# A change to a kernel

A Trainium2 kernel in raw Bass. Each change is traced through the code before it is run; then its result is given, and at the end why.

## The inputs

From the reference program:

~~~python
D_MODEL = 2048
BATCH = 1
SEQ = 512
DEPTH = 1
DEC_BATCH = 1
DEC_SEQ = 32
PAST_LEN = 512
CHUNK = 64
CONV_DIM = D_MODEL // 2
CONV_WIDTH = 31
GLA_HEADS = 4
GLA_DK = D_MODEL // 16
GLA_DV = D_MODEL // 8
GLA_RANK = 16
GLA_TAU = 16.0
QK_DIM = GLA_HEADS * GLA_DK
V_DIM = GLA_HEADS * GLA_DV
IN_COLS = 2 * CONV_DIM + 2 * QK_DIM + 2 * V_DIM + GLA_RANK
PEER_HEADS = 8
PEER_NKEYS = 128
PEER_TOPK = 16
PEER_DKEY = 256
PEER_BLOCK = 128
N_EXPERTS = PEER_NKEYS * PEER_NKEYS
LN_EPS = 1e-5
ALPHA = (2.0 * DEPTH) ** 0.25
BETA = (8.0 * DEPTH) ** -0.25
kernel_name = 'hymba_conformer_gla_peer_stream'
_drawn_inputs = setup_inputs
def setup_inputs(seed: int = 0) -> dict:
    key = jax.random.key(seed)
    ks = jax.random.split(key, 24)
    nrm = lambda i, shape, s: jax.random.normal(ks[i], shape, jnp.float32) * s
    dsc = D_MODEL ** -0.5
    w_in = jnp.concatenate([
        nrm(0, (DEPTH, D_MODEL, CONV_DIM), dsc * BETA),
        nrm(1, (DEPTH, D_MODEL, CONV_DIM), dsc),
        nrm(2, (DEPTH, D_MODEL, 2 * QK_DIM), dsc),
        nrm(3, (DEPTH, D_MODEL, V_DIM), dsc * BETA),
        nrm(4, (DEPTH, D_MODEL, V_DIM + GLA_RANK), dsc),
    ], axis=-1)
    return {
        'x_prompt': nrm(5, (BATCH, SEQ, D_MODEL), 1.0),
        'x_sample': nrm(6, (DEC_BATCH, DEC_SEQ, D_MODEL), 1.0),
        'state_conv': nrm(7, (DEPTH, DEC_BATCH, CONV_WIDTH - 1, CONV_DIM), 0.5),
        'state_gla': nrm(8, (DEPTH, DEC_BATCH, GLA_HEADS, GLA_DK, GLA_DV), 0.5),
        'w_in': w_in,
        'conv_w': nrm(9, (DEPTH, CONV_WIDTH, CONV_DIM), CONV_WIDTH ** -0.5),
        'conv_b': nrm(10, (DEPTH, CONV_DIM), 0.02),
        'conv_ln_g': 1.0 + nrm(11, (DEPTH, CONV_DIM), 0.02),
        'conv_ln_b': nrm(12, (DEPTH, CONV_DIM), 0.02),
        'gla_gate_w': nrm(13, (DEPTH, GLA_RANK, QK_DIM), GLA_RANK ** -0.5),
        'gla_gate_b': 1.0 + nrm(14, (DEPTH, QK_DIM), 0.1),
        'gla_norm_g': 1.0 + nrm(15, (DEPTH, V_DIM), 0.02),
        'w_out': nrm(16, (DEPTH, D_MODEL, D_MODEL), dsc * BETA),
        'ln1_g': 1.0 + nrm(17, (DEPTH, D_MODEL), 0.02),
        'ln1_b': nrm(18, (DEPTH, D_MODEL), 0.02),
        'peer_w_query': nrm(19, (DEPTH, D_MODEL, PEER_HEADS * PEER_DKEY), dsc),
        'peer_sub_keys': nrm(20, (DEPTH, PEER_HEADS, 2, PEER_NKEYS, PEER_DKEY // 2), (PEER_DKEY // 2) ** -0.5),
        'peer_u': nrm(21, (DEPTH, N_EXPERTS, D_MODEL), dsc),
        'peer_v': nrm(22, (DEPTH, N_EXPERTS, D_MODEL), BETA),
        'ln2_g': 1.0 + nrm(23, (DEPTH, D_MODEL), 0.02),
        'ln2_b': jax.random.normal(jax.random.fold_in(key, 99), (DEPTH, D_MODEL), jnp.float32) * 0.02,
    }
def setup_inputs(seed=0):
    import zlib
    import numpy as np
    out = dict(_drawn_inputs(seed))
    spreads = {}
    factors = {'conv_ln_g': 3.089,
     'conv_ln_b': 3.152,
     'gla_norm_g': 3.164,
     'ln2_g': 2.882,
     'ln2_b': 2.846}
    for name, (base, spread) in spreads.items():
        noise = np.random.default_rng([zlib.crc32(name.encode()), seed]).standard_normal(out[name].shape)
        drawn = base * np.exp(spread * noise) if base else spread * noise
        out[name] = __import__('jax').numpy.asarray(drawn.astype(out[name].dtype))
    for name, factor in factors.items():
        out[name] = (out[name] * factor).astype(out[name].dtype)
    return out
~~~

## The kernel

This version passes the check below. Parts that the changes do not touch are left out, as marked.

~~~python
from contextlib import ExitStack
import numpy as np
import concourse.bass as bass
from concourse import mybir
from concourse.alu_op_type import AluOpType as ALU
F32 = mybir.dt.float32
F32R = mybir.dt.float32r
BF16 = mybir.dt.bfloat16
U32 = mybir.dt.uint32
I32 = mybir.dt.int32
ACT = mybir.ActivationFunctionType
AX = mybir.AxisListType.X
P = 128
TP, TS = 512, 32
T = TP + TS
TH = T // 2
D = 2048
KT = D // P
# ... lines 19 to 21 left out
EXT = NPAD + TP + NPAD + TS
YL = EXT - NPAD
HEADS, DK, DV, RANK = 4, 128, 256, 16
TAU = 16.0
CH = 64
NC = TP // CH
PH, NKEY, TOPK = 8, 128, 16
TT = 5
# ... lines 30 to 47 stand in the diff
NP = (NKEY - KU) // 2
HK = KT // 2
def n_op(kind, i):
    if kind == 4:
        return 7 * i + 8 if i + 1 < NP else 7 * i + 6
# ... lines 53 to 63 left out
assert NOPS == 7 * NP and 2 * KU % 16 == 0 and NP % 2 == 0
class Counts:
# ... lines 66 to 73 left out
    def inc(self, ins, sem):
        ins.then_inc(sem, 1)
        self.base[sem.name] = self.base.get(sem.name, 0) + 1
    def done(self, ins, sem):
        self.inc(ins, sem)
        self.eng.wait_ge(sem, self.value(sem))
    def lag(self, ins, sem):
        self.inc(ins, sem)
# ... lines 82 to 86 left out
class _Loop:
# ... lines 88 to 92 left out
        self.before = dict(self.c.base)
        self.c.loops.append((reg, self.per))
        return reg
    def __exit__(self, *e):
        self.c.loops.pop()
        if e[0] is None:
            for name in set(self.c.base) | set(self.per):
                got = self.c.base.get(name, 0) - self.before.get(name, 0)
                assert got == self.per.get(name, 0), (name, got, self.per.get(name, 0))
                self.c.base[name] = self.before.get(name, 0) + self.n * got
        return self.fori.__exit__(*e)
def program(nc, xT, w_in, w_f, w_out, w_q, u_t, v_t, conv_state, conv_w, conv_vec, gla_state,
# ... lines 105 to 107 left out
    with ctx:
        lo0 = -(-nc.sbuf_base // 32) * 32
        def at(name, shape, dt, off):
            return nc.alloc_sbuf_tensor_at(name, shape, dt, offset=lo0 + off)
        def sem(name):
            return ctx.enter_context(nc.semaphore(name))
        ROW = T * 4
        X0, X1 = 0, KT * ROW
        M0, M1 = 2 * KT * ROW, 3 * KT * ROW
        R0 = 4 * KT * ROW
        TILE = KT * P * 4
        C0 = R0 + 6 * TILE
        S0 = C0 + 2656
        xh = at("xh", [P, KT, T], F32R, X0)
        xl = at("xl", [P, KT, T], F32R, X1)
        r1 = at("r1", [P, KT, T], F32, X0)
        mh = at("mh", [P, KT, T], F32R, M0)
        ml = at("ml", [P, KT, T], F32R, M1)
        x_raw = at("x_raw", [P, KT, T], F32, M0)
# ... lines 127 to 129 left out
        ident = at("ident", [P, P], F32, C0)
# ... lines 131 to 137 left out
        z = at("z", [P, 6, T], F32, M0)
        bcum = at("bcum", [P, T], F32, M0 + 6 * ROW)
        keep = at("keep", [P, T], F32, M0 + 7 * ROW)
# ... lines 141 to 143 left out
        qe = [at(f"qe{u}", [P, T], F32, M0 + (14 + u) * ROW) for u in range(2)]
        ke = [at(f"ke{u}", [P, T], F32, M1 + (14 + u) * ROW) for u in range(2)]
        masks = at("masks", [CH, 7, CH], F32, S0)
        gw = at("gw", [RANK, HEADS, P], F32, S0 + 1792)
        flr = at("flr", [RANK, T], F32, S0 + 3840)
        vN = at("vN", [CH, NC + 1, DV], F32, S0 + 6016)
        scT = at("scT", [CH, NC + 1, CH], F32, S0 + 15232)
        dist1 = at("dist1", [P, T], F32, S0 + 17536)
        s_new = at("s_new", [P, DV], F32, S0 + 19712)
        cwt = at("cwt", [P, CT, CW], F32, S0 + 20768)
        dist = [dist0, dist1]
        stmp = at("stmp", [CH, NC + 1, CH], F32, M1 + 9216)
        hf = at("hf", [P, CT, T], F32, M1 + CT * ROW)
        E0 = M0 + CT * ROW
        ext = at("ext", [P, 2, EXT], F32, E0)
        csum1 = at("csum1", [P, T], F32, E0 + 2 * EXT * 4)
        csum2 = at("csum2", [P, T], F32, E0 + 2 * EXT * 4 + ROW)
        E1 = E0 + 2 * EXT * 4 + 2 * ROW
        cst = at("cst", [P, CT, NPAD], F32, E1)
        cpo = at("cpo", [P, 2, CT, NPAD], F32, E1 + CT * NPAD * 4)
        assert E1 + 3 * CT * NPAD * 4 <= M0 + 14 * ROW
        F0 = M1 + CT * ROW
# ... lines 166 to 169 left out
        sum1 = at("sum1", [P, T], F32, S0 + 9344)
        sum2 = at("sum2", [P, T], F32, S0 + 11520)
        sq = at("sq", [P, T], F32, S0 + 13696)
        tmp = [at(f"tmp{u}", [P, T], F32, S0 + 15872 + u * ROW) for u in range(2)]
        NX = 8
        x2t = [at(f"x2t{u}", [P, T], F32, S0 + u * ROW) for u in range(NX)]
        SC = 4
        qT = at("qT", [P, 2, T], F32, M0)
        skT = at("skT", [P, 2 * PH, P], F32, M0 + 2 * ROW)
        o = M1
        sc = at("sc", [P, SC, TT, P], F32, o); o += SC * TT * P * 4
# ... lines 181 to 185 left out
        si = at("si", [P, 2, TT, 16], U32, o); o += 640
        sif = at("sif", [P, 2, TT, 16], F32, o); o += 640
        bs = at("bs", [P, TT, 16], F32, o); o += 320
        pos = at("pos", [P, TT, 16], U32, o); o += 320
        pab = at("pab", [P, 2, TT, 16], U32, o); o += 640
        pabf = at("pabf", [P, 2, TT, 16], F32, o); o += 640
        assert o <= M1 + KT * ROW, o - M1
        picks = at("picks", [P, 3, TT, PH, 16], F32, S0)
        gsum = at("gsum", [P, TT * PH], F32, S0 + 7680)
        ROWD = TD * 4
# ... lines 196 to 231 stand in the diff
        XT = HK * TH * 4
        t1h, t1l, t2h = [at(n, [P, HK, TH], F32R, M0 + 4 * ROW + j * XT) for j, n in enumerate(("t1h", "t1l", "t2h"))]
        t2l, t4h, t4l = [at(n, [P, HK, TH], F32R, M1 + j * XT) for j, n in enumerate(("t2l", "t4h", "t4l"))]
        xt_raw = at("xt_raw", [P, HK, TH], F32, M1 + 3 * XT)
        wraw2 = at("wraw2", [P, KT, P], F32, M1 + 3 * XT)
        assert 4 * ROW + 3 * XT == KT * ROW and 4 * XT == KT * ROW
        ps = ctx.enter_context(nc.psum_tensor("ps", [P, 8, 512], F32))
        x_in = [sem(f"x_in{i}") for i in range(4)]
# ... lines 240 to 245 left out
        dve, act = sem("dve_step"), sem("act_step")
# ... lines 247 to 268 left out
        q_out, s_mm, s_out, topk_s, gd_s, ge_s, picks_s = (
# ... lines 270 to 274 left out
        g_in = [sem(f"g_pair{q}_in") for q in range(EG // 2)]
        h_in = [sem(f"h_pair{q}_in") for q in range(EG // 2)]
        h_out, w_s, y_add = sem("gelu_out"), sem("w_ready"), sem("y_added")
# ... lines 278 to 283 left out
        wp_s, wh_s = sem("w_product"), sem("w_hi")
# ... lines 285 to 288 left out
        ids_s, rows_in, dlo, slot_s, y_sp_s, y_turn, y_sp_u = (
            sem("slot_ids"), sem("v_rows_laid"), sem("w_lo_split_dve"), sem("slot_added"),
            sem("slots_done"), sem("slots_turned"), sem("turned_used"))
        sh_in = [sem(f"slot_h_in{b}") for b in range(ALL // HB)]
# ... lines 293 to 297 left out
        g_rows = g_flat.rearrange("(g j e t) -> g j e t", j=P, e=EG, t=TD)
        v_rows = nc.dram_tensor("v_rows", (NKEY * P, D), F32, kind="Internal").ap()
        x2_dram = nc.dram_tensor("x2_scratch", (P, KT, T), F32, kind="Internal").ap()
        h_flat = h_dram.rearrange("n p u t -> (n p u t)")
        h_slots = h_flat[0:NKEY * P * SD]
        h_slot = h_slots.rearrange("(n u p t) -> n p u t", u=2, p=P, t=SD)
        h_elem = h_slots.rearrange("(a o) -> a o", o=1)
        h_dense = h_flat[NKEY * P * SD:].rearrange("(g p n u t) -> g n p u t", g=NG, p=P, u=2, t=TD)
        h_group = h_flat[NKEY * P * SD:].rearrange("(g p q) -> g p q", g=NG, p=P)
# ... lines 307 to 309 left out
        assert BLK * HEADS == A_OUT and 2 * HEADS == CT
        A_V = A_U + KU
        D0 = A_V
        halves = [slice(h * TH, (h + 1) * TH) for h in range(2)]
# ... lines 314 to 318 left out
        chunks = [(c, c * CH, CH) for c in range(NC)] + [(NC, TP, TS)]
        def parts(a):
            return a.rearrange("p (h t) -> p h t", h=2)
        def zr(u):
            return ps[:, 2 * u:2 * u + 2, 0:TH]
        def yr(u):
            return ps[:, 4 + 2 * u:6 + 2 * u, 0:TH]
        def yd(u, d):
            return ps[:, 4 + 2 * u + d, 0:TD]
        KEEP = {0: 0, 1: 1, 2: 3}
        TURN = 2
        def f(ap):
            return ap.bitcast(F32)
        def raw(t, half):
            w = (wraw[:, 1], wraw[:, 0], wraw2[:])[t % 3]
            return w[:, half * HK:(half + 1) * HK]
        def op_part(w, q):
            return w[:, q // 2, (q % 2) * HK:(q % 2 + 1) * HK]
        def x_part(a, c, h):
            return a[:, c * HK:(c + 1) * HK, halves[h]]
        op_temp = ps[:, 6:8, :].rearrange("p b (k c) -> p (b k) c", c=P)
        def op_src(kind, i):
            return {1: lambda: raw(2 * i, 0), 2: lambda: raw(2 * i, 1), 3: lambda: raw(2 * i, 1),
                    4: lambda: raw(2 * i + 1, 1), 5: lambda: op_temp, 6: lambda: op_temp,
                    7: lambda: raw(2 * i + 1, 0)}[kind]()
        def bank(kind):
# ... lines 345 to 350 stand in the diff
            def load(dst, src, s):
                sp.dma_start(dst, src).then_inc(s, 16)
            def tile(src, u):
                load(wraw[:, u], src, w_in_s[u])
            def pairs(w):
# ... lines 356 to 362 left out
            for dst, src in ((ident, ident_in), (iota, iota_in), (cvec, conv_vec), (gb, gate_b), (ng, norm_g),
# ... lines 364 to 389 left out
            def v_rows_in(g, m):
                for d in range(2):
                    to = v_dst[g, m, d] if isinstance(g, int) else v_dst[bass.ds(g, 1), m, d].rearrange("o j e c -> (o j) e c")
                    fr = v_src[g, m, d] if isinstance(g, int) else v_src[bass.ds(g, 1), m, d].rearrange("o j e c -> (o j) e c")
                    load(to, fr, rows_in)
# ... lines 395 to 411 left out
            def g_pair(g, q):
                a = g_rows[g] if isinstance(g, int) else g_rows[bass.ds(g, 1)].rearrange("o j e t -> (o j) e t")
                load(gt[:, 2 * q:2 * q + 2], a[:, 2 * q:2 * q + 2], g_in[q])
            def h_pair(g, q):
                a = h_dense[g, q] if isinstance(g, int) else h_dense[bass.ds(g, 1), q].rearrange("o p u t -> (o p) u t")
                load(hg[:, 2 * q:2 * q + 2], a, h_in[q])
# ... lines 418 to 420 left out
            def used(g, q):
                sp.wait_ge(wp_s, g * EG + (2 * q + 2))
# ... lines 423 to 432 left out
            def acc_load(j):
                load(acc[:, 4 * j:4 * j + 4], x2_dram[:, 4 * j:4 * j + 4], acc_in[j])
# ... lines 435 to 466 left out
            with sp.Fori(1, NG - 2) as g:
                v_group_in(g)
            v_group_in(NG - 2, True)
            for m in range(EG):
                v_tile_in(NG - 1, m)
            for k in range(0, KT, 2):
                sp.wait_ge(n2_out, k + 2)
                sp.dma_start(y_out[:, k:k + 2], acc[:, k:k + 2]).then_inc(y_st, 16)
            sp.wait_ge(y_st, 16 * (KT // 2))
        @block.gpsimd
        def _(pool):
            nc.gpsimd.memset(ones[:], 1.0).then_inc(ones_set, 1)
            def lo(n, u, freed):
# ... lines 480 to 482 left out
                nc.gpsimd.tensor_tensor(wl[:, u], wraw[:, u], f(wh[:, u]), ALU.subtract).then_inc(wlo, 1)
# ... lines 484 to 490 left out
            for c in range(CT):
                pool.wait_ge(mixh_s, c + 3)
                nc.gpsimd.tensor_tensor(ml[:, c], yf[:, c], f(mh[:, c]), ALU.subtract).then_inc(mixc_s, 1)
# ... lines 494 to 497 left out
            for k in range(KT):
                pool.wait_ge(x2h_s, k + 1)
                nc.gpsimd.tensor_tensor(xl[:, k], x2t[k % NX][:], f(xh[:, k]), ALU.subtract).then_inc(x2_s, 1)
            lo_pairs(A_Q // 2 + 1, D0 // 2)
            def column(a, x, s):
                return a[:, s:s + 1] if s < SLOTS else x[:, s - SLOTS:s - SLOTS + 1]
            def v_gather(s):
                if s >= 3:
                    pool.wait_ge(slot_s, s - 2)
                nc.gpsimd.indirect_dma_start(
                    gath[s % 3][:], None, v_rows,
                    bass.IndirectOffsetOnAxis(ap=column(s_ids, x_ids, s), axis=0)).then_inc(sv_in[s % 3], 16)
            def h_gather(s):
                nc.gpsimd.indirect_dma_start(
# ... lines 512 to 520 stand in the diff
            pool.wait_ge(pk_s, 16 * 3 * NB)
            def put(idx, gate):
                nc.gpsimd.indirect_dma_start(
                    g_elem, bass.IndirectOffsetOnAxis(ap=idx, axis=0), gate, None,
                    compute_op=ALU.add).then_inc(g_put, 16)
            for h in range(PH):
                if h:
                    pool.wait_ge(g_put, 16 * PUTS * h)
# ... lines 529 to 546 stand in the diff
                pool.wait_ge(n2_pool, 2 * i + 1)
                nc.gpsimd.tensor_tensor(acc[:, k], acc[:, k], fsum2[:], ALU.mult).then_inc(n2_pool, 1)
        @block.tensor
        def _(pe):
            mat = nc.tensor.matmul
            def job(u, n, ah, al, out, waits, first_k=None, ks=range(KT), begin=True, end=True, split=None):
# ... lines 553 to 557 left out
                for k in ks:
                    if first_k:
                        first_k(k)
                    for w, m in ((wh, ah), (wh, al), (wl, ah)):
                        for h in range(2):
                            ins = mat(out[:, h], w[:, u, k], m[:, k, halves[h]],
# ... lines 564 to 568 left out
            for k in range(KT):
                if k % 4 == 0:
                    pe.wait_ge(x_in[k // 4], 16)
                for h in range(2):
                    ins = mat(ps[0:RANK, 4 + h, 0:TH], wf_raw[:, k], x_raw[:, k, halves[h]],
                              start=(k == 0), stop=(k == KT - 1))
            ins.then_inc(f_mm, 1)
            def mean_mm(s1, s2, b, wait, value, done):
                pe.wait_ge(wait, value)
                for j, s in enumerate((s1, s2)):
                    for i in range(2):
                        ins = mat(ps[:, b + 2 * j + i, 0:TH], ones[:], s[:, halves[i]], start=True, stop=True)
# ... lines 581 to 597 left out
            def gla(h):
# ... lines 599 to 603 left out
                for i in range(2):
                    ins = mat(ps[:, 4 + i, 0:TH], gw[:, h], flr[:, halves[i]], start=True, stop=True)
# ... lines 606 to 608 left out
                for l in range(7):
# ... lines 610 to 618 left out
                    for c, t0, n in chunks:
# ... lines 620 to 622 left out
                        ins = mat(ps[0:n, bank, col:col + n], a[:, t0:t0 + n], m[:, t0:t0 + n],
# ... lines 624 to 628 left out
                for c in range(NC):
                    for v in range(2):
                        col = (c % 2) * DV + v * P
                        ins = nc.tensor.transpose(ps[0:CH, 4 + c // 2, col:col + P],
                                                  z[:, 2 + v, c * CH:(c + 1) * CH], ident[:])
# ... lines 634 to 654 left out
                mat(ps[:, 4, 0:DV], kdN[0:TS, NC], vN[0:TS, NC], start=True, stop=True).then_inc(p_mm, 1)
# ... lines 656 to 708 left out
            def key_scores(u, n):
                pe.wait_ge(q_out, n + 1)
                if not (isinstance(n, int) and n < 2):
                    pe.wait_ge(s_out, n - 1)
# ... lines 713 to 734 left out
            def product(kind, ready, waits, bh, bl, q):
# ... lines 736 to 739 left out
                for k in range(HK):
                    for w, m in ((ah, bh), (ah, bl), (al, bh)):
                        ins = mat(bank(kind), w[:, k], m[:, k], start=(k == 0 and w is ah and m is bh),
                                  stop=(k == HK - 1 and w is al))
# ... lines 744 to 760 left out
            pe.wait_ge(s_out, NQ)
# ... lines 762 to 765 left out
            def v_products(v, u, d, e, out, begin, end):
                for w, m in ((wh, Wh[v]), (wh, Wl[v]), (wl, Wh[v])):
                    ins = mat(out, w[:, u, d * EG + e], m[:, e],
                              start=(begin and e == 0 and w is wh and m is Wh[v]),
                              stop=(end and e == EG - 1 and w is wl))
                return ins
            def v_out(i, u, d):
                k = 2 * u + d if isinstance(i, int) and i == 0 else None
                return (ps[:, KEEP[k], 0:TD], True) if k in KEEP else (yd(u, d), False)
            def v_tile(g, v, i, u):
                pe.wait_ge(dlo, (g * EG + (A_V + u + 1 - D0)) + i * 2)
                pe.wait_ge(w_s, g * EG + EG)
                for d in range(2):
                    pe.wait_ge(y_add, g * KT + (i * 4 + (2 * u + d + 1)))
                    out, kept = v_out(i, u, d)
                    for e in range(EG):
                        ins = v_products(v, u, d, e, out, not kept or (isinstance(g, int) and g == 0),
                                         not kept or (isinstance(g, int) and g == NG - 1))
                    ins.then_inc(mm, 1)
            def v_tiles(g, v, i0):
                with pe.Fori(i0, EG // 2) as i:
                    for u in range(2):
                        v_tile(g, v, i, u)
            def v_group(g, v):
                for u in range(2):
                    v_tile(g, v, 0, u)
                v_tiles(g, v, 1)
# ... lines 793 to 795 left out
            for e in range(EG):
                pe.wait_ge(w_s, e + 1)
# ... lines 798 to 801 left out
            v_tile(0, 0, 0, 1)
            v_tiles(0, 0, 1)
            v_group(1, 1)
            with pe.Fori(1, NG // 2 - 1) as g:
                for v in range(2):
                    v_group(g * 2 + v, v)
            pe.wait_ge(blk_sum, 7 * NP)
            pe.wait_ge(y_sp_s, 1)
            for m in range(EG):
                v_tile(NG - 2, 0, m // 2, m % 2)
                if m < 4:
                    if m:
                        pe.wait_ge(y_sp_u, m)
                    for j in range(4):
                        k = 4 * m + j
                        ins = nc.tensor.transpose(ps[:, TURN, j * P:(j + 1) * P], y_sp[:, k * P:(k + 1) * P], ident[:])
# ... lines 818 to 827 stand in the diff
            C = Counts(a)
            go = nc.scalar.activation
            def hi(n, u, freed):
                a.wait_ge(w_in_s[u], n * 8 + (16 - 8 * u))
                if freed is not None:
                    a.wait_ge(mm, freed)
                go(wh[:, u], wraw[:, u], ACT.Copy).then_inc(whi, 1)
            a.sem_inc(h_out, 2)
            for i in range(4):
                a.wait_ge(x_in[i], 16)
                go(xh[:, 4 * i:4 * i + 4], x_raw[:, 4 * i:4 * i + 4], ACT.Copy).then_inc(x_hi, 1)
# ... lines 839 to 841 left out
            go(parts(flr[:]), ps[0:RANK, 4:6, 0:TH], ACT.Copy).then_inc(f_out, 1)
# ... lines 843 to 858 left out
            def conv_gate(c):
# ... lines 860 to 863 left out
                go(ext[:, e, NPAD:NPAD + TH], ps[:, 2, 0:TH], ACT.Sigmoid)
                go(ext[:, e, NPAD + TH:e_state], ps[:, 3, 0:TP - TH], ACT.Sigmoid)
                go(ext[:, e, e_sample:EXT], ps[:, 3, TP - TH:TH], ACT.Sigmoid).then_inc(sg_s, 1)
# ... lines 867 to 876 left out
            def evict(h, j):
# ... lines 878 to 883 left out
                go(parts(z[:, j]), zr(j % 2), ACT.Silu if j >= 4 else ACT.Copy,
# ... lines 885 to 890 left out
            def gla(h):
# ... lines 892 to 917 left out
                go(vN[:, 0:NC].rearrange("p (b c) v -> p b (c v)", c=2), ps[0:CH, 4:8, :], ACT.Copy).then_inc(vt_out, 1)
                a.wait_ge(vt_mm, 2 * h + 2)
                go(vN[0:TS, NC], ps[0:TS, 4, 0:DV], ACT.Copy).then_inc(vt_out, 1)
                a.wait_ge(kt_mm, h + 1)
                go(kdN[:, 0:NC].rearrange("p (b c) v -> p b (c v)", c=4), ps[0:CH, 4:6, :], ACT.Copy)
                go(kdN[0:TS, NC], ps[0:TS, 6, 0:P], ACT.Copy).then_inc(kt_out, 1)
# ... lines 924 to 935 left out
                for v in range(2):
                    go(z[:, 2 + v, 0:TP], ps[:, 4 + v, :], ACT.Copy)
                    go(ke[v][:, 0:TP], ps[:, 4 + v, :], ACT.Square)
                go(z[:, 2:4, TP:T], ps[:, 6, 0:2 * TS].rearrange("p (v t) -> p v t", v=2), ACT.Copy)
                for v in range(2):
                    ins = go(ke[v][:, TP:T], ps[:, 6, v * TS:(v + 1) * TS], ACT.Square)
                ins.then_inc(o_out, 1)
                if not nxt:
# ... lines 944 to 947 left out
                    for i in range(2):
                        r = slice(i * CT // 2, (i + 1) * CT // 2)
# ... lines 950 to 961 left out
            for i in range(2):
                a.wait_ge(hf_in, 16)
                go(mh[:, CT + 4 * i:CT + 4 * i + 4], hf[:, 4 * i:4 * i + 4], ACT.Copy).then_inc(mixh_s, 1)
            for c in range(CT + 1):
# ... lines 966 to 969 left out
                if c:
                    a.wait_ge(ysilu_s, c)
                    go(mh[:, c - 1], yf[:, c - 1], ACT.Copy).then_inc(mixh_s, 1)
# ... lines 973 to 985 left out
            for k in range(KT + 1):
# ... lines 987 to 990 left out
                if k:
                    a.wait_ge(x2a_s, k)
                    go(xh[:, k - 1], x2t[(k - 1) % NX][:], ACT.Copy).then_inc(x2h_s, 1)
            a.wait_ge(sc_set, 1)
            def q_evict(u, n, hi_next):
# ... lines 996 to 998 left out
                go(parts(qT[:, u]), zr(u), ACT.Copy).then_inc(q_out, 1)
                if hi_next:
                    hi(n + (A_Q + 2), u, None)
            def score_evict(n, slot, first=False):
                a.wait_ge(s_mm, n + 1)
# ... lines 1004 to 1010 stand in the diff
                    score_evict(n - 1, n - 1, True)
            with a.Fori(1, NQ // SC - 1) as i:
                for j in range(SC):
                    q_evict(j % 2, i * SC + j, True)
                    score_evict(i * SC + (j - 1), (j - 1) % SC)
# ... lines 1016 to 1024 left out
            def h_store(p):
                g, n, b = p // 4, p % 4, p % 2
                a.dma_start(h_dense[g, n], hb[:, b, :, 0:TD]).then_inc(h_st[b], 16)
                a.dma_start(h_slot[p], hb[:, b, :, TD:T]).then_inc(h_st[b], 16)
            def x_sum_hi(to, n):
                a.wait_ge(xt_s, n)
                go(to, xt_raw[:], ACT.Copy).then_inc(xt_hi, 1)
            def op_round(kind, i):
# ... lines 1033 to 1042 left out
                go(op_part(wh, q), op_src(kind, i), ACT.Copy).then_inc(op_hi, 1)
# ... lines 1044 to 1048 left out
            for n in range(KU):
# ... lines 1050 to 1062 left out
                if n == 13:
                    a.wait_ge(gd_s, 1)
                    go(picks[:, 0], picks[:, 0], ACT.Exp).then_inc(ge_s, 1)
# ... lines 1066 to 1071 left out
            for i in range(NP):
# ... lines 1073 to 1075 left out
                go(hblk(i, 0, 0), bank(1), ACT.Copy).then_inc(part_s, 1)
# ... lines 1077 to 1088 left out
            for e in range(EG):
                a.wait_ge(wp_s, e + 1)
                go(Wh[0][:, e], wt[e % 2][:], ACT.Copy).then_inc(wh_s, 1)
                if e == 3:
                    a.wait_ge(prod, NOPS)
                    hi(A_V + 1, 1, None)
            pair_out(NP - 1)
# ... lines 1096 to 1102 stand in the diff
                    if 3 <= m < 7:
                        w_round(g, v, [2 * (m - 3), 2 * (m - 3) + 1])
            with a.Fori(0, (NG - 2) // 2) as i:
                for v in range(2):
                    v_rounds(i * 2 + v, 1 - v)
            v_rounds(NG - 2, 1)
            for m in range(EG):
                n = (NG - 1) * EG + m
                if m + 2 < EG:
                    hi(A_V + n + 2, m % 2, A_V + 2 * n + 2)
                for k in (2 * m, 2 * m + 1):
                    a.wait_ge(y_add, AHEAD + (NG - 1) * KT + k + 1)
                    if k >= 2:
                        a.wait_ge(n2_used, k - 1)
                    go(fsq[k % 2][:], acc[:, k], ACT.Square).then_inc(n2_sq, 1)
            root_to_psum(fsum2, HEADS + 2)
            go(fsum2[:], fsum2[:], ACT.Sqrt).then_inc(root_s, 1)
            for k in range(KT):
# ... lines 1121 to 1124 left out
                go(acc[:, k], acc[:, k], ACT.Identity, scale=lvec[:, 2, k:k + 1],
# ... lines 1126 to 1129 left out
            a.wait_ge(g_zero, 16 * 2 * NG)
# ... lines 1131 to 1133 left out
        def _(v_):
            C = Counts(v_)
            tt_, ts_, stt_, cp = (nc.vector.tensor_tensor, nc.vector.tensor_scalar,
# ... lines 1137 to 1143 left out
            for i in range(4):
                s = slice(4 * i, 4 * i + 4)
                v_.wait_ge(x_hi, i + 1)
                C.inc(tt_(xl[:, s], x_raw[:, s], f(xh[:, s]), ALU.subtract), x_lo)
# ... lines 1148 to 1158 left out
            def gla(h):
                q, k, c1 = z[:, 0], z[:, 1], 2 * h + 1
                v_.wait_ge(gz_ra, h + 1)
                C.done(ts_(parts(bcum[:]), yr(0), gb[:, h:h + 1], 0.0, ALU.add, ALU.min), gz_rd)
# ... lines 1163 to 1166 left out
                C.done(tt_(ke[0][:], bcum[:], qe[0][:], ALU.subtract), dve)
                C.done(nc.vector.tensor_tensor_scan(bcum[:], keep[:], ke[0][:], 0.0, ALU.mult, ALU.add), dve)
                def distances(l):
# ... lines 1170 to 1172 left out
                    tt_(d[:, :, 0], mid, b[:, :, 0], ALU.subtract)
                    C.done(tt_(d[:, :, 1], b[:, :, 1], mid, ALU.subtract), dist_s)
                def take_scores(l):
# ... lines 1176 to 1184 left out
                    C.done(tt_(dst[0:TS, NC, 0:TS], ps[0:TS, b + 1, 0:TS], masks[0:TS, l, 0:TS], ALU.mult), sc_out)
                    ins = tt_(scT[:, 0:NC], scT[:, 0:NC], stmp[:, 0:NC], ALU.add)
                    if l > 1:
                        ins = tt_(scT[0:TS, NC, 0:TS], scT[0:TS, NC, 0:TS], stmp[0:TS, NC, 0:TS], ALU.add)
# ... lines 1189 to 1246 left out
                for v in range(2):
                    j = 2 * h + v
                    to = hf[:, j] if h == HEADS - 1 else z[:, 2 + v]
# ... lines 1250 to 1333 left out
            C.done(nc.vector.memset(sc[:], 0.0), sc_set)
            v_.wait_ge(rmean_mm, 1)
            norm_stats(D, sum1, sum2, tmp[0], yr)
            v_.wait_ge(g_zero, 16 * 2 * NG)
            for k0 in range(0, KT, 2):
                for k in (k0, k0 + 1):
# ... lines 1340 to 1342 left out
                    C.inc(stt_(parts(x2t[k % NX][:]), yr(0), -1.0 / D, parts(r1[:, k]), ALU.mult, ALU.add), dve)
                for k in (k0, k0 + 1):
                    v_.wait_ge(dve, C.value(dve) - (k == k0))
                    C.inc(tt_(parts(x2t[k % NX][:]), parts(x2t[k % NX][:]), yr(1), ALU.mult), x2n_s)
            LOWEST = -3.0e38
            def top16(vals, work, best, num, used):
                for tt in range(TT):
                    ins = nc.vector.max(best[:, tt, 0:8], vals[:, tt])
                C.done(ins, dve)
                for tt in range(TT):
                    nc.vector.max_index(num[:, tt, 0:8], best[:, tt, 0:8], vals[:, tt])
                    ins = nc.vector.match_replace(work[:, tt], best[:, tt, 0:8], vals[:, tt], LOWEST)
                C.done(ins, used)
                for tt in range(TT):
                    ins = nc.vector.max(best[:, tt, 8:16], work[:, tt])
                C.done(ins, dve)
                for tt in range(TT):
                    ins = nc.vector.max_index(num[:, tt, 8:16], best[:, tt, 8:16], work[:, tt])
# ... lines 1361 to 1363 left out
            for h in range(PH):
                for p in range(2):
                    v_.wait_ge(s_out, 2 * h + p + 1)
                    top16(sc[:, (2 * h + p) % SC], scw, sv[:, p], si[:, p], topk_s)
# ... lines 1368 to 1372 left out
                cp(picks[:, 0, :, h], bs[:])
                ts_(pab[:, 0], pos[:], 4, None, ALU.logical_shift_right)
                C.done(ts_(pab[:, 1], pos[:], 15, None, ALU.bitwise_and), dve)
# ... lines 1376 to 1378 left out
                for p in range(2):
# ... lines 1380 to 1382 left out
                    C.done(nc.vector.tensor_reduce(picks[:, 1 + p, :, h], oh[:], AX, ALU.add), dve)
            g2 = picks[:, 0].rearrange("p t h k -> p (t h) k")
            C.done(cp(gsum[:], g2[:, :, 0]), dve)
            gs_b = gsum[:].unsqueeze(2).to_broadcast([P, TT * PH, 16])
            C.done(tt_(g2, g2, gs_b, ALU.subtract), gd_s)
            v_.wait_ge(x2_s, KT)
            def x_sum(first, then, n):
                C.done(tt_(xt_raw[:], *first, ALU.subtract), dve)
# ... lines 1391 to 1395 left out
            def x_sum_lo(to, hi, n):
                v_.wait_ge(xt_hi, n)
                C.done(tt_(to, xt_raw[:], f(hi), ALU.subtract), xt_lo)
            def xb(a, c, h):
                return f(x_part(a, c, h))
            x_sum((xb(xh, 0, 1), xb(xh, 0, 0)), ((xb(xl, 0, 1), ALU.add), (xb(xl, 0, 0), ALU.subtract)), 1)
# ... lines 1402 to 1406 left out
            x_sum((xb(xh, 1, 1), xb(xh, 0, 1)), ((xb(xl, 1, 1), ALU.add), (xb(xl, 0, 1), ALU.subtract)), 4)
# ... lines 1408 to 1411 left out
            def sparse(a):
                return picks[:, a, SPARSE].rearrange("p h k -> p (h k)")
            C.done(tt_(s_h[:], ident[:], iota[:], ALU.mult), dve)
            C.done(nc.vector.tensor_reduce(s_tok[:], s_h[:], AX, ALU.add), dve)
            cp(s_gate[:], sparse(0))
# ... lines 1417 to 1434 stand in the diff
            C.done(ts_(g_idx[:], g_idx[:], EG - 1, None, ALU.bitwise_and), dve)
            C.done(cp(g_col[0][:], g_idx[:]), dve)
            C.done(ts_(g_col[0][:], g_col[0][:], float(TD - P * TD), None, ALU.mult), dve)
            C.done(stt_(g_col[1][:], flat(1), float(P * TD), g_col[0][:], ALU.mult, ALU.add), dve)
            C.done(stt_(g_col[0][:], flat(2), float(EG * TD), g_col[1][:], ALU.mult, ALU.add), dve)
            for tt in G_TILES:
                ins = ts_(g_col[1][:, tt], g_col[0][:, tt], s_tok[:], float(TOPK_TILES[tt][0]), ALU.add, ALU.add)
            C.done(ins, dve)
            for tt in G_TILES:
                ins = cp(g_idx[:, tt], g_col[1][:, tt])
            C.done(ins, g_ids)
            def op_low(kind, i, n):
                v_.wait_ge(op_hi, n + 1)
                q = op_slot(kind, i)
                C.inc(tt_(op_part(wl, q), op_src(kind, i), f(op_part(wh, q)), ALU.subtract), op_lo)
            def op_low_of(kind, i):
                op_low(kind, i, n_op(kind, i))
            def sum1_of(i):
                t = 2 * i + 1
                v_.wait_ge(pair_in[t % 3], 16 * (t // 3 + 1))
                C.inc(tt_(op_temp, raw(t, 0), raw(t, 1), ALU.add), op_sum)
            def sum2_of(i):
                C.inc(tt_(op_temp, op_temp, raw(2 * i, 0), ALU.subtract), op_sum)
            def sum4_of(i):
                C.inc(tt_(raw(2 * i, 1), raw(2 * i, 1), op_temp, ALU.subtract), op_sum)
            def sum3_of(i):
                C.inc(tt_(raw(2 * i + 1, 0), raw(2 * i, 0), raw(2 * i + 1, 0), ALU.subtract), op_sum)
            def block(kind, i, to, src):
# ... lines 1463 to 1465 left out
                C.done(tt_(hblk(i, *to), hblk(i, *src), bank(kind), ALU.add), blk_sum)
# ... lines 1467 to 1492 left out
                block(5, i, (1, 1), (1, 0))
                if i + 1 < NP:
                    op_low_of(4, i)
                    op_low_of(5, i + 1)
                    sum2_of(i + 1)
# ... lines 1498 to 1513 stand in the diff
                    C.base[y_add.name] += 1
                    return
                v_.wait_ge(mm, A_V + 2 * n + d + 1)
                k = 2 * (n % EG) + d
                a_ = acc[:, k, 0:TD]
                if k in KEEP:
                    C.done(stt_(a_, a_, ALPHA, ps[:, KEEP[k], 0:TD], ALU.mult, ALU.add), y_add)
                elif n < EG:
                    v_.wait_ge(acc_in[k // 4], 16)
                    C.done(stt_(a_, a_, ALPHA, yd(n % 2, d), ALU.mult, ALU.add), y_add)
                else:
                    C.done(tt_(a_, a_, yd(n % 2, d), ALU.add), y_add)
            def v_lo_split(n):
                v_.wait_ge(whi, A_V + n + 1)
                v_.wait_ge(mm, A_V + 2 * n - 2)
                C.inc(tt_(wl[:, n % 2], wraw[:, n % 2], f(wh[:, n % 2]), ALU.subtract), dlo)
            def slot(s):
                if s % HB == 0:
                    v_.wait_ge(sh_in[s // HB], 16 * HB)
                    if s < SLOTS:
# ... lines 1534 to 1540 stand in the diff
                    C.inc(ts_(y[:], gath[s % 3][:], w, None, ALU.mult), slot_s)
                else:
                    v_.wait_ge(slot_s, s)
                    C.inc(stt_(y[:], gath[s % 3][:], w, y[:], ALU.mult, ALU.add), slot_s)
            def w_lo(e):
                v_.wait_ge(wh_s, e + 1)
                C.inc(tt_(Wl[0][:, e], wt[e % 2][:], f(Wh[0][:, e]), ALU.subtract), w_s)
            for e in range(EG):
                if e % 2 == 0:
                    v_.wait_ge(g_in[e // 2], 16)
                    v_.wait_ge(h_in[e // 2], 16)
                if e >= 2:
                    v_.wait_ge(w_s, e - 1)
                C.inc(tt_(wt[e % 2][:], hg[:, e], gt[:, e], ALU.mult), wp_s)
                if e == 1:
                    v_lo_first(0)
                if e:
                    w_lo(e - 1)
            w_lo(EG - 1)
# ... lines 1560 to 1569 stand in the diff
                if n == (NG - 2) * EG:
                    v_.wait_ge(slot_s, SLOTS)
                    v_.sem_inc(y_sp_s, 1)
                if n > (NG - 2) * EG and m <= 4:
                    v_.wait_ge(y_turn, m)
                    a_ = acc[:, 4 * m - 4:4 * m, T - P:T]
                    C.inc(stt_(a_, a_, ALPHA, ps[:, TURN].rearrange("p (k t) -> p k t", k=4), ALU.mult, ALU.add),
# ... lines 1577 to 1584 stand in the diff
                for s in todo[:1]:
                    slot(s)
                v_lo_split(n + 2)
                for s in todo[1:]:
# ... lines 1589 to 1601 stand in the diff
                v_.wait_ge(n2_sq, k + 1)
                C.done(tt_(fsum2[:], fsum2[:], fsq[k % 2][:], ALU.add), n2_used)
            v_.sem_inc(n2_st, 1)
            v_.wait_ge(n2_mm, 1)
            norm_stats(D, fsum1, fsum2, fsq[0], yr)
            for k in range(KT):
                if k not in POOL_K:
                    a_ = parts(acc[:, k])
                    C.done(stt_(a_, yr(0), -1.0 / D, a_, ALU.mult, ALU.add), dve)
                    C.inc(tt_(a_, a_, yr(1), ALU.mult), n2_dve)
# ... lines 1612 to 1620 left out
def kernel(x_prompt, x_sample, state_conv, state_gla, w_in, conv_w, conv_b, conv_ln_g, conv_ln_b,
# ... lines 1622 to 1637 left out
    pv = np.asarray(peer_v)[0].reshape(NG, EG, P, EG, 2, P).transpose(0, 3, 2, 4, 1, 5)
    ins = {
# ... lines 1640 to 1645 left out
        "v_t": np.ascontiguousarray(pv).reshape(NG * EG, P, KT, P),
# ... lines 1647 to 1656 left out
        "ident": np.eye(P, dtype=np.float32),
# ... lines 1658 to 1671 left out
    y = np.asarray(r["out_y"]).transpose(2, 1, 0).reshape(T, D)
# ... lines 1673 to 1678 left out
~~~

## The check

Each version is built for the chip and then run in the instruction-level simulator with its race detector on. The run must end, and the outputs must be finite and agree with the reference within bounds. A version can fail by a data race, a semaphore race, a deadlock, NaN or inf, wrong values, a read of memory that it has not written, or a refusal by the build. The simulator fills memory that was never written with NaN and refuses most reads of bytes that still belong to an earlier tile.

## Change 1, to the kernel above

~~~diff
--- before.py
+++ after.py
@@ -30,18 +30,19 @@
 EG = 8
 NG = NKEY // EG
 GC = 32
-TD = 384
+TD = 352
 SD = T - TD
 NGC = TD // GC
 SLOTS = PH * TOPK
-NB = P // TS
+XB = SD - P
+NB = P // XB
 XSLOTS = SLOTS // NB
 ALL = SLOTS + XSLOTS
 HB = 32
 EPS = 1e-5
 ALPHA = 2.0 ** 0.25
 AHEAD = 4
-TOPK_TILES = ((0, P), (P, P), (2 * P, P), (T - P, P), (TD, TS))
+TOPK_TILES = ((0, P), (P, P), (2 * P, P), (T - P, P), (TD, XB))
 SPARSE, REST = 3, 4
 LEVELS = (32, 16, 8, 4, 2, 1)
 KU = 16
@@ -196,36 +197,36 @@
         g_col = [at(f"g_col{i}", [P, TT, P], dt, S0 + 7840 + i * TT * P * 4) for i, dt in enumerate((F32, F32, U32))]
         g_idx = g_col.pop()
         x_ids = at("x_ids", [P, XSLOTS], U32, S0 + 15520)
-        x_hid = at("x_hid", [P, XSLOTS], U32, S0 + 15648)
-        x_gate = at("x_gate", [P, XSLOTS], F32, S0 + 15776)
-        r_ids = at("r_ids", [TS, SLOTS], U32, S0 + 15904)
-        r_hid = at("r_hid", [TS, SLOTS], U32, S0 + 16416)
-        x_h = at("x_h", [P, XSLOTS], F32, S0 + 16928)
-        x_w = at("x_w", [P, XSLOTS], F32, S0 + 17056)
-        r_f = at("r_f", [TS, SLOTS], F32, S0 + 17184)
-        fold = at("fold", [P, TS], F32, S0 + 17696)
+        x_hid = at("x_hid", [P, XSLOTS], U32, S0 + 15776)
+        x_gate = at("x_gate", [P, XSLOTS], F32, S0 + 16032)
+        r_ids = at("r_ids", [XB, SLOTS], U32, S0 + 16288)
+        r_hid = at("r_hid", [XB, SLOTS], U32, S0 + 16800)
+        x_h = at("x_h", [P, XSLOTS], F32, S0 + 17312)
+        x_w = at("x_w", [P, XSLOTS], F32, S0 + 17568)
+        r_f = at("r_f", [XB, SLOTS], F32, S0 + 17824)
+        fold = at("fold", [P, XB], F32, S0 + 18336)
         zeros = at("zeros", [P, 4, TD], F32, S0)
-        s_ids = at("s_ids", [P, SLOTS], U32, S0 + 17824)
-        s_hid = at("s_hid", [P, SLOTS], U32, S0 + 18336)
-        s_gate = at("s_gate", [P, SLOTS], F32, S0 + 18848)
-        s_h = at("s_h", [P, SLOTS], F32, S0 + 19360)
-        s_w = at("s_w", [P, SLOTS], F32, S0 + 19872)
-        s_tok = at("s_tok", [P, 1], F32, S0 + 20384)
+        s_ids = at("s_ids", [P, SLOTS], U32, S0 + 18592)
+        s_hid = at("s_hid", [P, SLOTS], U32, S0 + 19104)
+        s_gate = at("s_gate", [P, SLOTS], F32, S0 + 19616)
+        s_h = at("s_h", [P, SLOTS], F32, S0 + 20128)
+        s_w = at("s_w", [P, SLOTS], F32, S0 + 20640)
+        s_tok = at("s_tok", [P, 1], F32, S0 + 21152)
         hb = at("hb", [P, 2, 2, T], F32, M0)
         Wh = [at(f"Wh{v}", [P, EG, TD], F32R, X0 + v * 2 * EG * ROWD) for v in range(2)]
         Wl = [at(f"Wl{v}", [P, EG, TD], F32R, X0 + v * 2 * EG * ROWD + EG * ROWD) for v in range(2)]
         G0 = X0 + 4 * EG * ROWD
         gath = [at(f"gath{v}", [P, D], F32, G0 + v * D * 4) for v in range(3)]
         y_x = at("y_x", [P, D], F32, G0 + 3 * D * 4)
-        HG = G0 + 4 * D * 4
-        assert M0 + 4 * ROW <= HG and HG + EG * ROWD <= M0 + 4 * ROW + 2 * HK * TH * 4
+        HG = M0 + 4 * ROW
+        assert G0 + 4 * D * 4 <= HG and HG + EG * ROWD <= M0 + 4 * ROW + 2 * HK * TH * 4
         y_sp = at("y_sp", [P, D], F32, HG + EG * ROWD)
         assert HG + EG * ROWD + D * 4 <= M1
         acc = at("acc", [P, KT, T], F32, M1)
         gt = at("gt", [P, EG, TD], F32, S0)
         hg = at("hg", [P, EG, TD], F32, HG)
-        wt = [at(f"wt{v}", [P, TD], F32, S0 + EG * ROWD + v * ROWD) for v in range(2)]
-        assert (EG + 2) * ROWD <= 15520
+        wt = [at(f"wt{v}", [P, TD], F32, S0 + EG * ROWD + v * ROWD) for v in range(3)]
+        assert (EG + 3) * ROWD <= 15520
         fsum1 = at("fsum1", [P, T], F32, M0)
         fsum2 = at("fsum2", [P, T], F32, M0 + ROW)
         fsq = [at(f"fsq{u}", [P, T], F32, M0 + (2 + u) * ROW) for u in range(2)]
@@ -345,6 +346,10 @@
             return ps[:, {1: 4, 6: 4, 2: 1, 4: 2, 3: 2, 5: 3, 7: 5}[kind], 0:TH]
         def hblk(i, r, h):
             return hb[:, i % 2, r, halves[h]]
+        STEP0, STEPS = 6, (NG - 1) * EG - 8
+        def slots_at(n):
+            i = n - STEP0
+            return range(i * ALL // STEPS, (i + 1) * ALL // STEPS) if 0 <= i < STEPS else ()
         block = ctx.enter_context(nc.Block())
         @block.sync
         def _(sp):
@@ -512,9 +517,9 @@
                     column(s_h, x_h, s), None, h_elem,
                     bass.IndirectOffsetOnAxis(ap=column(s_hid, x_hid, s), axis=0)).then_inc(sh_in[s // HB], 16)
             pool.wait_ge(g_ids, 1)
-            r_gate = picks[0:TS, 0, REST].rearrange("p h k -> p (h k)")
+            r_gate = picks[0:XB, 0, REST].rearrange("p h k -> p (h k)")
             for b in range(NB):
-                to, fr = slice(b * TS, (b + 1) * TS), slice(b * XSLOTS, (b + 1) * XSLOTS)
+                to, fr = slice(b * XB, (b + 1) * XB), slice(b * XSLOTS, (b + 1) * XSLOTS)
                 for dst, src in ((x_ids, r_ids), (x_hid, r_hid), (x_gate, r_gate)):
                     nc.gpsimd.dma_start(dst[to], src[:, fr]).then_inc(pk_s, 16)
             pool.wait_ge(g_zero, 16 * 2 * NG)
@@ -529,18 +534,28 @@
                 for k in range(TOPK):
                     c = h * TOPK + k
                     for tt in G_TILES:
-                        put(g_idx[:, tt, c:c + 1], picks[:, 0, tt, h, k:k + 1])
+                        n = min(P, TD - TOPK_TILES[tt][0])
+                        put(g_idx[0:n, tt, c:c + 1], picks[0:n, 0, tt, h, k:k + 1])
             pool.wait_ge(ids_s, 1)
             pool.wait_ge(rows_in, 16 * 2 * NKEY)
             pool.wait_ge(prod, NOPS)
             for v in range(2):
                 pool.wait_ge(h_st[v], 32 * (NKEY // 4))
+            def w_products(g, q):
+                pool.wait_ge(g_in[q], g * 16 + 16)
+                pool.wait_ge(h_in[q], g * 16 + 16)
+                for e in (2 * q, 2 * q + 1):
+                    pool.wait_ge(w_s, g * EG + max(0, e - 2))
+                    nc.gpsimd.tensor_tensor(wt[e % 3][:], hg[:, e], gt[:, e], ALU.mult).then_inc(wp_s, 1)
             for s in range(HB):
                 h_gather(s)
-            for s in range(ALL):
-                v_gather(s)
-                if s + HB < ALL:
-                    h_gather(s + HB)
+            for n in range((NG - 1) * EG):
+                if 3 <= n % EG < 7:
+                    w_products(n // EG + 1, n % EG - 3)
+                for s in slots_at(n):
+                    v_gather(s)
+                    if s + HB < ALL:
+                        h_gather(s + HB)
             pool.wait_ge(root_s, HEADS + 4)
             for i, k in enumerate(POOL_K):
                 nc.gpsimd.tensor_tensor(acc[:, k], acc[:, k], fsum1[:], ALU.subtract).then_inc(n2_pool, 1)
@@ -818,10 +833,15 @@
                     ins.then_inc(y_turn, 1)
             pe.wait_ge(y_sp_u, 4)
             pe.wait_ge(y_sp_s, 2)
-            for k in range(KT):
-                ins = mat(ps[:, TURN, k * TS:(k + 1) * TS], y_x[:, k * P:(k + 1) * P], fold[:], start=True, stop=True)
-            ins.then_inc(y_turn, 1)
-            v_group(NG - 1, 1)
+            for j in range(NB):
+                if j:
+                    pe.wait_ge(y_sp_u, 5)
+                for k in range(HK):
+                    ins = mat(ps[:, TURN, k * XB:(k + 1) * XB], y_x[:, (j * HK + k) * P:(j * HK + k + 1) * P], fold[:],
+                              start=True, stop=True)
+                ins.then_inc(y_turn, 1)
+                v_tile(NG - 1, 1, 0, j)
+            v_tiles(NG - 1, 1, 1)
             mean_mm(fsum1, fsum2, 4, n2_st, 1, n2_mm)
         @block.scalar
         def _(a):
@@ -1004,7 +1024,7 @@
                 if not first:
                     a.wait_ge(topk_s, n - (SC - 1))
                 go(sc[:, slot, 0:4].rearrange("p q k -> p (q k)"), ps[:, 4 + 2 * (slot % 2), :], ACT.Copy)
-                go(sc[0:TS, slot, 4], ps[0:TS, 5 + 2 * (slot % 2), 0:P], ACT.Copy).then_inc(s_out, 1)
+                go(sc[0:XB, slot, 4], ps[0:XB, 5 + 2 * (slot % 2), 0:P], ACT.Copy).then_inc(s_out, 1)
             for n in range(SC):
                 q_evict(n % 2, n, True)
                 if n:
@@ -1096,7 +1116,7 @@
             def w_round(g, v, es):
                 for e in es:
                     a.wait_ge(wp_s, g * EG + (EG + e + 1))
-                    go(Wh[v][:, e], wt[e % 2][:], ACT.Copy).then_inc(wh_s, 1)
+                    go(Wh[v][:, e], wt[e % 3][:], ACT.Copy).then_inc(wh_s, 1)
             def v_rounds(g, v):
                 for m in range(EG):
                     hi(g * EG + (A_V + m + 2), m % 2, g * KT + (A_V + 2 * m + 2))
@@ -1417,18 +1437,15 @@
             C.done(stt_(s_w[:], sparse(1), float(P), sparse(2), ALU.mult, ALU.add), dve)
             cp(s_ids[:], s_w[:])
             C.done(ts_(s_h[:], s_w[:], float(SD), s_tok[:], ALU.mult, ALU.add), dve)
-            C.done(ts_(s_h[:], s_h[:], float(TS), None, ALU.add), dve)
+            C.done(ts_(s_h[:], s_h[:], float(XB), None, ALU.add), dve)
             C.done(cp(s_hid[:], s_h[:]), dve)
             def rest(a):
-                return picks[0:TS, a, REST].rearrange("p h k -> p (h k)")
+                return picks[0:XB, a, REST].rearrange("p h k -> p (h k)")
             C.done(stt_(r_f[:], rest(1), float(P), rest(2), ALU.mult, ALU.add), dve)
             cp(r_ids[:], r_f[:])
-            C.done(ts_(r_f[:], r_f[:], float(SD), s_tok[0:TS], ALU.mult, ALU.add), dve)
+            C.done(ts_(r_f[:], r_f[:], float(SD), s_tok[0:XB], ALU.mult, ALU.add), dve)
             C.done(cp(r_hid[:], r_f[:]), dve)
-            C.done(tt_(fold[:], ident[:, 0:TS], ident[:, TS:2 * TS], ALU.add), dve)
-            for b in range(2, NB):
-                ins = tt_(fold[:], fold[:], ident[:, b * TS:(b + 1) * TS], ALU.add)
-                C.done(ins, ids_s if b == NB - 1 else dve)
+            C.done(tt_(fold[:], ident[:, 0:XB], ident[:, XB:2 * XB], ALU.add), ids_s)
             def flat(a):
                 return picks[:, a].rearrange("p t h k -> p t (h k)")
             C.done(cp(g_idx[:], flat(1)), dve)
@@ -1498,16 +1515,10 @@
             def v_lo_first(n):
                 v_.wait_ge(whi, A_V + n + 1)
                 C.inc(tt_(wl[:, n], wraw[:, n], f(wh[:, n]), ALU.subtract), dlo)
-            def w_products(g, es):
-                v_.wait_ge(g_in[es[0] // 2], g * 16 + 16)
-                v_.wait_ge(h_in[es[0] // 2], g * 16 + 16)
-                for e in es:
-                    v_.wait_ge(w_s, g * EG + es[0])
-                    C.inc(tt_(wt[e % 2][:], hg[:, e], gt[:, e], ALU.mult), wp_s)
             def w_lows(g, v, es):
                 for e in es:
                     v_.wait_ge(wh_s, g * EG + e + 1)
-                    C.inc(tt_(Wl[v][:, e], wt[e % 2][:], f(Wh[v][:, e]), ALU.subtract), w_s)
+                    C.inc(tt_(Wl[v][:, e], wt[e % 3][:], f(Wh[v][:, e]), ALU.subtract), w_s)
             def add_y(n, d):
                 if n < (NG - 1) * EG and 2 * (n % EG) + d in KEEP:
                     v_.sem_inc(y_add, 1)
@@ -1534,7 +1545,8 @@
                         b = slice(s, s + HB)
                         C.done(tt_(s_w[:, b], s_h[:, b], s_gate[:, b], ALU.mult), dve)
                     else:
-                        C.done(tt_(x_w[:], x_h[:], x_gate[:], ALU.mult), dve)
+                        b = slice(s - SLOTS, s - SLOTS + HB)
+                        C.done(tt_(x_w[:, b], x_h[:, b], x_gate[:, b], ALU.mult), dve)
                 v_.wait_ge(sv_in[s % 3], 16 * (s // 3 + 1))
                 y, w = (y_sp, s_w[:, s:s + 1]) if s < SLOTS else (y_x, x_w[:, s - SLOTS:s - SLOTS + 1])
                 if s in (0, SLOTS):
@@ -1560,10 +1572,6 @@
             v_.wait_ge(w_s, EG)
             block(4, NP - 1, (1, 0), (1, 0))
             v_lo_first(1)
-            STEP0, STEPS = EG, (NG - 1) * EG - EG - 2
-            def slots_at(n):
-                i = n - STEP0
-                return range(i * ALL // STEPS, (i + 1) * ALL // STEPS) if 0 <= i < STEPS else ()
             assert SLOTS in slots_at((NG - 3) * EG) or SLOTS < slots_at((NG - 3) * EG)[0]
             for n in range((NG - 1) * EG):
                 g, m = n // EG, n % EG
@@ -1577,8 +1585,6 @@
                           y_sp_u)
                 if 4 <= m < 8:
                     w_lows(g + 1, (g + 1) % 2, [2 * (m - 4), 2 * (m - 4) + 1])
-                if 3 <= m < 7:
-                    w_products(g + 1, [2 * (m - 3), 2 * (m - 3) + 1])
                 for d in range(2):
                     add_y(n, d)
                 todo = list(slots_at(n))
@@ -1589,13 +1595,17 @@
                     slot(s)
             v_.wait_ge(slot_s, ALL)
             v_.sem_inc(y_sp_s, 1)
-            v_.wait_ge(y_turn, 5)
-            a_ = acc[:, :, TD:T - P]
-            C.done(stt_(a_, a_, ALPHA, ps[:, TURN].rearrange("p (k t) -> p k t", k=KT), ALU.mult, ALU.add), dve)
+            def add_rest(j, done):
+                v_.wait_ge(y_turn, 5 + j)
+                a_ = acc[:, j * HK:(j + 1) * HK, TD:T - P]
+                C.done(stt_(a_, a_, ALPHA, ps[:, TURN].rearrange("p (k t) -> p k t", k=HK), ALU.mult, ALU.add), done)
+            add_rest(0, y_sp_u)
             nc.vector.memset(fsum1[:], 0.0)
             C.done(nc.vector.memset(fsum2[:], 0.0), dve)
             for k in range(KT):
                 add_y((NG - 1) * EG + k // 2, k % 2)
+                if k == 3:
+                    add_rest(1, dve)
                 if k % 2 and k < KT - 4:
                     v_lo_split((NG - 1) * EG + k // 2 + 2)
                 C.done(tt_(fsum1[:], fsum1[:], acc[:, k], ALU.add), dve)
~~~

### Trace

1. The hunks, in order.
   - Constants: TD 384→352, SD = 544−352 = 192, XB = 64, NB = 2, XSLOTS = 64, ALL = 192. The last top-k tile is (352, 64).
   - SBUF map: `x_*`, `r_*`, `fold` and `s_*` move. ROWD becomes 1408, which shifts `Wh`, `Wl`, `gath` and `y_x`. HG is pinned to M0+4·ROW, and there are three `wt`.
   - `slots_at` is hoisted, with STEP0 = 6 and STEPS = 112.
   - Pool: 64-row index copies, clipped puts, and `w_products` moved here from DVE, incrementing `wp_s`.
   - PE: the `y_x` fold is split into two halves in bank TURN, with a wait on `y_sp_u` 5.
   - ACT: the score tile uses XB rows, and casts read `wt[e % 3]`.
   - DVE: XB offsets, one-add `fold`, no products, `x_w` by block, `add_rest` twice.

2. Constants. The tiles cover tokens 0–383, 416–543 and 352–415. Dense tile 2 overlaps the last tile on 352–383. The put uses n = min(128, 352−256) = 96 rows, so each token is added once. The slot offset is t = 64+tok for tokens 416–543 (`float(XB)`) and t = tok for 352–415. The largest element number is 16384·192 = 3,145,728, below 2^24. The dense one is 16384·352 = 5,767,168, also exact in fp32.

3. S0 map. x_ids 15520, x_hid 15776, x_gate 16032, r_ids 16288, r_hid 16800, x_h 17312, x_w 17568, r_f 17824, fold 18336, s_ids 18592, s_hid 19104, s_gate 19616, s_h 20128, s_w 20640, s_tok 21152..21156. No neighbours overlap, and `cwt` already reached 20768+8·31·4 = 21760. With `wt`, 11·1408 = 15488 ≤ 15520. This closes.

4. X and M map. ROW = 2176 and M0 = 32·2176 = 69632. G0 = 32·1408 = 45056. The three `gath` end at 45056+24576 = 69632. So `y_x` occupies 69632..77824, which is M0..M0+8192. HG = 78336, so the first assert holds (77824 ≤ 78336). `hg` ends at 89600 ≤ 95744. `y_sp` ends at 97792 ≤ 104448. The build asserts pass.
   Who else owns M0..M0+8192? `hb` does, as do `fsum1` (M0..+2176), `fsum2` (+2176..+4352), `fsq[0]` (+4352..+6528) and `fsq[1]` (+6528..+8704). For `hb`, Pool waits `h_st` for both buffers before any gather, and `y_x` is first written at slot 128, so that closes. The `fsum`/`fsq` overlap is carried to step 8.

5. Pool products. Is `wp_s`, now incremented by two engines, a semaphore race? DVE makes increments 1..8 for group 0. Pool's first is for g=1, e=0, behind `pool.wait_ge(w_s, g * EG + max(0, e - 2))`, that is w_s ≥ 8. The eighth `w_s` follows wh_s 8, which follows wp_s 8. The two sets are ordered.
   Buffers: e=3 rewrites wt[0] after w_s ≥ 8g+1, so the low part of e=0 is done, and it waited for ACT's cast. e=7 rewrites wt[1] after w_s ≥ 8g+5, the low part of e=4. Group 0's wt[0] and wt[1] are free at w_s 8. Operands are fp32 SBUF, legal for Pool, and the later shared-port lock costs time only.

6. Deadlock between products and gathers? At m=4 Pool needs the low part of e=0, made by DVE at m=4. That needs ACT's round at m=3, which needs Pool's m=3 products. DVE reaches m=4 after its step-3 slots, whose gathers Pool issued in step 3. At m=6, e=7 needs the low part of e=4 from DVE m=6, which needs ACT m=5 and Pool m=5. PE tile n needs `y_add` from DVE step n−2. No cycle appears. Pool's `rows_in` wait depends on SP lines left out, so nothing is concluded from it.
   Slots: n=6 takes slot 0, n=104 starts at 98·192//112 = 168 > 128 (the assert holds), and n=117 takes 190 and 191. A gather of s waits for slot s−3, at an earlier step. Closed.

7. Split fold, PSUM side. 8·64 = 512 columns is exactly bank 2. `y_sp_u` is 4 after n = 113..116. `add_rest(0, y_sp_u)` makes it 5, and PE waits for 5 before refilling the bank. DVE reads the second half after y_turn ≥ 6. Columns 352..415 of `acc` rows 8..15 are finished at k==3, before `fsum1` adds row 8. The bank handshake closes.

8. Split fold, SBUF side. What protects the `y_x` source until PE has read it twice?
   PE at j=0 reads y_x columns 0..1023, bytes M0..M0+4096, increments `y_turn` to 5 and runs `v_tile(NG - 1, 1, 0, 0)`. At j=1 it waits `y_sp_u` 5 and reads columns 1024..2047, bytes M0+4096..M0+8192.
   DVE after `add_rest(0, y_sp_u)`, which waited only for y_turn 5, runs at once:
   `nc.vector.memset(fsum1[:], 0.0)`
   `C.done(nc.vector.memset(fsum2[:], 0.0), dve)`
   `fsum1` lies in the consumed half. `fsum2` is M0+2176..M0+4352, and its last 256 bytes are y_x columns 1024..1087. The j=1 matmul for k=0 reads columns 1024..1151. Both sides proceed from the same event, `y_sp_u` = 5. DVE's next wait on y_turn 6 is in `add_rest(1, dve)` at k==3, well after the memset. No wait puts the memset behind the j=1 read.

9. Second collision in that region. ACT's `go(fsq[k % 2][:], acc[:, k], ACT.Square)` for k=0 waits `y_add` ≥ AHEAD+240+1, which DVE gives after adding tile (NG−1, 0), d=0. That needs only PE's first `v_tile`, issued before the j=1 matmuls. It writes M0+4352..M0+6528, y_x columns 1088..1631, while PE may not have read them. For k=1, `fsq[1]` covers M0+6528..M0+8704, columns 1632..2047 among them. The `n2_used` wait starts at k ≥ 2, so it does not help. DVE's `fsum2` adds for k=0 and k=1 also precede its y_turn 6 wait.
   Does the preceding version's arrangement carry over? There one `y_turn` 5 followed all sixteen fold matmuls, so any write after it was safe. The split removed that guarantee, and the move of `y_x` from M0+4096 to M0 did not separate it from the scratch.

10. Remaining places. `x_w[:, b]` for s=160 uses columns 32..63 after sh_in[5] reaches 512; this closes. The index copies send 6 DMAs, matching 16·3·NB = 96. `fold` of two identity slices matches the two 64-partition blocks. `dlo` for the first two tiles of the last group comes from DVE steps 118 and 119, so the new PE order does not hang.

11. Weighing. The asserts, products on Pool, slot schedule and bank handshake hold. The `fsum2` memset against PE's second-half read of `y_x` is unordered on every schedule, and the `fsq` writes repeat it. Corrupted values could follow, but the race detector meets the unordered accesses first. The forecast is a data race in SBUF.

Verdict before the run: it fails with a data race (chance of passing: 4 in 100).

### Result

The version failed with a data race.

~~~text
RaceCondition: Single-core race (core 0)
READ(y_x_152) without proper synchronization with prior op WRITE(fsum2_161) which is DVE instruction #3156, but this READ is only synchronized with DVE instructions through #3154.
Prior Instruction I-21816 : DVE Memset out=[dt.float32@fsum2_161_set:[[544, 128], [1, 544]]] mode=Const constant=0  update:S[dve_step]++1
Current Instruction I-12052 :  PE Matmult wait:S[turned_used]>=5 out=[dt.float32@ps_set+1024:[[4096, 128], [1, 64]]] in=[dt.float32@fold_136_set:[[64, 128], [1, 64]], dt.float32@y_x_152_set+1024:[[2048, 128], [1, 128]]] start_tensor_calc=True stop_tensor_calc=True tile_size=(128, 128) tile_position=(0, 0) 
~~~

## Trying a fix

Steps 8 and 9 found it: the current PE Matmult reads `y_x` from element 1024 after `turned_used` ≥ 5, covering DVE only through #3154, while `fsum2` Memset is #3156. The scratch, `fsq` included, needs bytes apart from `y_x`; the spent `gath` buffers supply them and keep the split.

~~~diff
--- before.py
+++ after.py
@@ -228,7 +228,8 @@
         wt = [at(f"wt{v}", [P, TD], F32, S0 + EG * ROWD + v * ROWD) for v in range(3)]
         assert (EG + 3) * ROWD <= 15520
-        fsum1 = at("fsum1", [P, T], F32, M0)
-        fsum2 = at("fsum2", [P, T], F32, M0 + ROW)
-        fsq = [at(f"fsq{u}", [P, T], F32, M0 + (2 + u) * ROW) for u in range(2)]
+        assert 4 * ROW <= 3 * D * 4
+        fsum1 = at("fsum1", [P, T], F32, G0)
+        fsum2 = at("fsum2", [P, T], F32, G0 + ROW)
+        fsq = [at(f"fsq{u}", [P, T], F32, G0 + (2 + u) * ROW) for u in range(2)]
         XT = HK * TH * 4
         t1h, t1l, t2h = [at(n, [P, HK, TH], F32R, M0 + 4 * ROW + j * XT) for j, n in enumerate(("t1h", "t1l", "t2h"))]
~~~

The four scratch tiles take 8704 bytes from `G0`, inside the 24576 bytes of `gath` and clear of `Wl` and `y_x`. DVE waits for `slot_s` = `ALL` before the memsets, and ACT's first `fsq` write follows a later `y_add`, so every gather and its reader is finished. The remaining risk is a late user of the X region in left-out lines, or a values fault that the race hid; both look unlikely. Chance of passing: 88 in 100.

The patched version passed the check.

The run confirms that with `fsum1`, `fsum2` and `fsq` at `G0` the simulator finds no race and the values agree; the patched version was not run on a chip. It cures the fault, adds no wait, and keeps the split fold and its overlap with the scratch writes. It gives up no part of the change. The move of `fsq` was not tested apart from that of `fsum2`.

## Why change 1 failed

The rule is that a wait for a count covers only what the other engine did, or had itself waited for, before it raised that count; the skill's overview says that engines are ordered through semaphores alone. Before the change all sixteen fold matmuls stood before the one `y_turn` increment that DVE awaited. The fault is real on a chip too: PE still has `v_tile(NG - 1, 1, 0, 0)`, 48 matmuls, before the read, so the zeros likely land first and the read would then take them in place of `y_x` values (not run).

The trace in hindsight. Step 8 decided it, with the same buffers and the same event. Step 1 has slips: it lists `x_*` and `Wh` among the buffers that move, but `x_ids` stays at 15520, as step 3 has it, and `Wh[0]` stays at `X0`. It also gives DVE no products, but DVE still makes those of group 0, as step 5 has it. Nothing rests on these.

Step 9's second fault, ACT's squares into `fsq[0]` and `fsq[1]` over columns 1088..2047, follows from the code but is not in the message; the patched version does not have it, since both buffers moved.

The passing run supports steps 5 to 7 and 10 in the simulator: products on Pool, slot schedule, bank handshake, block-wise `x_w`. Step 6 left `rows_in` open because its SP lines are left out.

To carry over. When one batch of reads is split in two with a handshake between, recheck every buffer that shares bytes with the source: writes that the old single completion ordered may now start after the first half only.
